# A change to a kernel

A Trainium2 kernel in Tile for eight cores. Each change is traced through the code before it is run; then its result is given, and at the end why.

## The inputs

From the reference program:

~~~python
D_MODEL = 1024
BATCH = 1
SEQ = 512
DEPTH = 1
CHUNK = 64
HEAD_DIM = 64
H_SB = 8
H_CH = 8
W_SB = H_SB * HEAD_DIM
W_CH = H_CH * HEAD_DIM
MIX_WIDTH = W_SB + W_CH
LOOKBACK = 8
BAND = (LOOKBACK + 1) * CHUNK
REL_CLIP = 128
Q_BLOCK = 128
D_FF = 2816
PLE_DIM = 256
EPS = 1e-6
NEG_INF = -1e30
kernel_name = "hybrid_stickbreak_chunkattn_macaron_block"
_drawn_inputs = setup_float32
def setup_float32(seed: int = 0) -> dict:
    key = jax.random.key(0)
    ks = jax.random.split(key, 24)
    f32 = jnp.float32
    def w(k, shape, fan_in):
        return jax.random.normal(k, shape, f32) * (fan_in ** -0.5)
    def gain(k, n):
        return 1.0 + 0.05 * jax.random.normal(k, (DEPTH, n), f32)
    return {
        "x": jax.random.normal(ks[0], (BATCH, SEQ, D_MODEL), f32),
        "p": jax.random.normal(ks[1], (DEPTH, BATCH, SEQ, PLE_DIM), f32),
        "g_ffn1_pre": gain(ks[2], D_MODEL),
        "g_ffn1_post": gain(ks[3], D_MODEL),
        "w_ffn1_gate": w(ks[4], (DEPTH, D_MODEL, D_FF), D_MODEL),
        "w_ffn1_up": w(ks[5], (DEPTH, D_MODEL, D_FF), D_MODEL),
        "w_ffn1_down": w(ks[6], (DEPTH, D_FF, D_MODEL), D_FF),
        "g_mix_pre": gain(ks[7], D_MODEL),
        "g_mix_post": gain(ks[8], D_MODEL),
        "w_in": w(ks[9], (DEPTH, D_MODEL, 3 * MIX_WIDTH), D_MODEL),
        "g_out_sb": gain(ks[10], W_SB),
        "g_out_ch": gain(ks[11], W_CH),
        "rel_bias": 0.02 * jax.random.normal(ks[12], (DEPTH, H_CH, 2 * REL_CLIP + 1), f32),
        "w_out": w(ks[13], (DEPTH, MIX_WIDTH, D_MODEL), MIX_WIDTH),
        "g_ffn2_pre": gain(ks[14], D_MODEL),
        "g_ffn2_post": gain(ks[15], D_MODEL),
        "w_ffn2_gate": w(ks[16], (DEPTH, D_MODEL, D_FF), D_MODEL),
        "w_ffn2_up": w(ks[17], (DEPTH, D_MODEL, D_FF), D_MODEL),
        "w_ffn2_down": w(ks[18], (DEPTH, D_FF, D_MODEL), D_FF),
        "w_ple_proj": w(ks[19], (DEPTH, PLE_DIM, D_MODEL), PLE_DIM),
        "w_ple_gate": w(ks[20], (DEPTH, D_MODEL, D_MODEL), D_MODEL),
        "g_ple_post": gain(ks[21], D_MODEL),
    }
def setup_float32(seed=0):
    import zlib
    import numpy as np
    out = dict(_drawn_inputs(seed))
    spreads = {}
    factors = {'rel_bias': 8.0, 'g_ffn2_pre': 2.837, 'g_ffn2_post': 4.064, 'g_ple_post': 2.999}
    for name, (base, spread) in spreads.items():
        noise = np.random.default_rng([zlib.crc32(name.encode()), seed]).standard_normal(out[name].shape)
        drawn = base * np.exp(spread * noise) if base else spread * noise
        out[name] = __import__('jax').numpy.asarray(drawn.astype(out[name].dtype))
    for name, factor in factors.items():
        out[name] = (out[name] * factor).astype(out[name].dtype)
    return out
def setup_inputs():
    return {k: jnp.asarray(v).astype(jnp.bfloat16) for k, v in setup_float32(0).items()}
~~~

## The kernel

This version passes the check below.

~~~python
import numpy as np
import ml_dtypes
import concourse.bass as bass
from concourse import mybir
BF = mybir.dt.bfloat16
F32 = mybir.dt.float32
A = mybir.ActivationFunctionType
OP = mybir.AluOpType
AX = mybir.AxisListType
ET = mybir.EngineType
ALL8 = ("core_a", "core_b", "hbm")
GROUPS = [list(range(8))]
EPS = 1e-6
NEG = -1e30
def input_shard_spec():
    return {
        "w_ffn1_gate": (None, None, ALL8),
        "w_ffn1_up": (None, None, ALL8),
        "w_ffn1_down": (None, ALL8, None),
        "w_ffn2_gate": (None, None, ALL8),
        "w_ffn2_up": (None, None, ALL8),
        "w_ffn2_down": (None, ALL8, None),
        "rel_bias": (None, ALL8, None),
    }
def _consts():
    p = np.arange(128)
    ident = (p[:, None] == p[None, :]).astype(np.float32)
    sel = np.zeros((128, 2, 32), np.float32)
    for m in range(2):
        for q in range(128):
            sel[q, m, m * 16 + q % 16] = 1.0
    negl = -(p[:, None] >= p[None, :]).astype(np.float32)
    negones = -np.ones((128, 128), np.float32)
    maskneg = np.where(p[:, None] >= p[None, :], NEG, 0.0).astype(np.float32)
    anti = ident[:, ::-1].copy()
    blk2 = (p[:, None] // 64 == np.arange(2)[None, :]).astype(np.float32) / 512.0
    late = np.concatenate([sel.reshape(128, 64), negl, negones, maskneg, anti, blk2], axis=1)
    quad = (p[:, None] % 32 == p[None, :] % 32).astype(np.float32) / 1024.0
    return ident.astype(ml_dtypes.bfloat16), late.astype(ml_dtypes.bfloat16), quad
def kernel(tc, ins, outs):
    nc = tc.nc
    early_np, late_np, quad_np = _consts()
    early_d = nc.inline_tensor(early_np, name="kearly")
    late_d = nc.inline_tensor(late_np, name="klate")
    quad_d = nc.inline_tensor(quad_np, name="kquad")
    brow_d = nc.dram_tensor("bias_row", [1, 640], BF, kind="Internal")
    x = ins["x"][0]
    PE = nc.tensor
    DV = nc.vector
    AC = nc.scalar
    GP = nc.gpsimd
    SP = nc.sync
    def mm(out, lhsT, rhs, start, stop, free=False):
        return PE.matmul(out, lhsT=lhsT, rhs=rhs, start=start, stop=stop, skip_group_check=free)
    with tc.sbuf_pool(name="sb", bufs=1) as sb, tc.sbuf_pool(name="wk", bufs=2) as wk, \
            tc.psum_pool(name="ps", bufs=8) as ps, \
            tc.manual_schedule(engines={ET.PE, ET.Activation, ET.DVE, ET.Pool}):
        def bank(shape=(128, 512), dt=F32):
            return ps.tile(list(shape), dt, name="bank", tag="bank")
        def gate_on(dma, inst):
            tc.add_manual_dep(
                dma.ins, inst.ins.name,
                mybir.DependencyInfo(mybir.DependencyClass.Sync, mybir.DependencyReason.DATA),
                reason="weights after",
            )
        recv = {f: [sb.tile([128, 1024], BF, name=f"recv{f}{m}") for m in range(4)] for f in (1, 2)}
        ua = {f: [[sb.tile([128, 8, 4, 32], BF, name=f"ua{f}{T}{kh}") for kh in range(2)] for T in range(2)] for f in (1, 2)}
        oa = [sb.tile([128, 8, 32], BF, name=f"oa{T}") for T in range(2)]
        og_ = [sb.tile([128, 8, 256], BF, name=f"oall{T}") for T in range(2)]
        shared = [t[:] for f in (1, 2) for t in recv[f]] + [t[:] for f in (1, 2) for l in ua[f] for t in l]
        shared += [t[:] for t in oa] + [t[:] for t in og_]
        dz = sb.tile([128, 512], BF, name="dz")
        DV.memset(dz[:], 0.0)
        tiny = sb.tile([1, 2], F32, name="tiny")
        DV.memset(tiny[:], 0.0)
        mhalf = sb.tile([128, 2], F32, name="mhalf")
        DV.memset(mhalf[:], -0.5)
        brow = sb.tile([1, 640], BF, name="brow")
        DV.memset(brow[:], 0.0)
        def warm(n):
            b = bank()
            for _ in range(n):
                mm(b[:], dz[:, 0:128], dz[:], True, True)
        def table(func):
            AC.activation(tiny[:, 1:2], tiny[:, 0:1], func)
        xt = [sb.tile([128, 1024], BF, name=f"xt{j}") for j in range(4)]
        xperm = x.rearrange("(H s m a) d -> H m s a d", H=2, s=8, m=2, a=16)
        w1g = sb.tile([128, 8, 352], BF, name="w1g", tag="wgate")
        w1u = sb.tile([128, 8, 352], BF, name="w1u", tag="wup")
        gv = ins["w_ffn1_gate"][0].rearrange("(k p) f -> p k f", p=128)
        uv = ins["w_ffn1_up"][0].rearrange("(k p) f -> p k f", p=128)
        early = sb.tile([128, 128], BF, name="early")
        late = sb.tile([128, 578], BF, name="late")
        gst = sb.tile([8, 128], BF, name="gst")
        gst2 = sb.tile([32, 128], BF, name="gst2")
        def grow(q, dst, n, w):
            return q.dma_start(out=dst, in_=ins[n][0].rearrange("(k p) -> k p", p=w))
        def load_half(h):
            c = slice(512 * h, 512 * h + 512)
            for j in range(2):
                SP.dma_start(out=xt[j][:, c], in_=xperm[0, j][:, :, c])
        load_half(0)
        AC.dma_start(out=early[:], in_=early_d[:, :])
        grow(GP, gst[:], "g_ffn1_pre", 128)
        for i, n in enumerate(("g_mix_pre", "g_ffn2_pre")):
            grow(GP, gst2[8 * i:8 * i + 8, :], n, 128)
        grow(GP, gst2[16:24, 0:64], "g_out_sb", 64)
        grow(GP, gst2[16:24, 64:128], "g_out_ch", 64)
        grow(GP, gst2[24:32, :], "g_ffn2_post", 128)
        table(A.Silu)
        AC.dma_start(out=w1g[:, 0:4, :], in_=gv[:, 0:4, :])
        SP.dma_start(out=w1u[:, 0:4, :], in_=uv[:, 0:4, :])
        load_half(1)
        SP.dma_start(out=w1g[:, 4:8, :], in_=gv[:, 4:8, :])
        for j in (2, 3):
            SP.dma_start(out=xt[j][:], in_=xperm[1, j - 2])
        SP.dma_start(out=w1u[:, 4:6, :], in_=uv[:, 4:6, :])
        SP.dma_start(out=w1u[:, 6:8, :], in_=uv[:, 6:8, :])
        ident = early[:, 0:128]
        sel = late[:, 0:64].rearrange("p (m t) -> p m t", m=2)
        negl = late[:, 64:192]
        negones = late[:, 192:320]
        maskneg = late[:, 320:448]
        anti = late[:, 448:576]
        blk2 = late[:, 576:578]
        wd = {f: sb.tile([128, 3, 1024], BF, name=f"w{f}d") for f in (1, 2)}
        def load_down(f, after=None):
            w = ins[f"w_ffn{f}_down"][0]
            ds = [SP.dma_start(out=wd[f][:, 0:2, :], in_=w[0:256, :].rearrange("(k p) d -> p k d", p=128)),
                  SP.dma_start(out=wd[f][0:96, 2, :], in_=w[256:352, :])]
            if after is not None:
                for d in ds:
                    gate_on(d, after)
        load_down(1)
        SP.dma_start(out=late[:], in_=late_d[:, :])
        quad = sb.tile([128, 128], F32, name="quad")
        SP.dma_start(out=quad[:], in_=quad_d[:, :])
        gpost = {}
        pid = SP.partition_id()
        GPOST = ("g_ffn1_post", "g_mix_post", "g_ffn2_post", "g_ple_post")
        xo = [sb.tile([128, 256], BF, name=f"xo{T}") for T in range(2)]
        gp4 = sb.tile([128, 4, 256], BF, name="gp4")
        gpost = {n: gp4[:, i, :] for i, n in enumerate(GPOST)}
        def load_own(T):
            for q in range(4):
                SP.dma_start(out=xo[T][32 * q:32 * q + 32, :],
                             in_=x[bass.ds(pid * 32 + 256 * T, 32), 256 * q:256 * q + 256])
        def load_gain(i, after=None, eng=SP):
            g = ins[GPOST[i]][0]
            for q in range(4):
                d = eng.dma_start(out=gp4[32 * q:32 * q + 32, i, :],
                                 in_=bass.AP(g.tensor, g.offset + 256 * q, [[0, 32], [1, 256]]))
                if after is not None:
                    gate_on(d, after)
        wo = sb.tile([128, 8, 1024], BF, name="wo")
        wov = ins["w_out"][0].rearrange("(h r d) n -> h d r n", h=2, r=8)
        def load_wo(rh, after=None):
            for h in range(2):
                d = SP.dma_start(out=wo[64 * h:64 * h + 64, 4 * rh:4 * rh + 4, :], in_=wov[h, :, 4 * rh:4 * rh + 4, :])
                if after is not None:
                    gate_on(d, after)
        load_own(0)
        win = sb.tile([128, 8, 6, 64], BF, name="win")
        wiv = ins["w_in"][0].rearrange("(k p) (b c) -> p k b c", p=128, b=6)
        def load_win(blocks, after=None):
            for b in blocks:
                d = SP.dma_start(out=win[:, :, (0, 2, 4, 1, 3, 5)[b], :], in_=wiv[:, :, b, bass.ds(pid * 64, 64)])
                if after is not None:
                    gate_on(d, after)
        load_win((0, 1, 3, 4))
        load_own(1)
        rbrow = sb.tile([1, 257], BF, name="rbrow")
        winf = win[:].rearrange("p k b d -> p k (b d)")
        ptok = sb.tile([64, 256], BF, name="ptok")
        for T in range(2):
            SP.dma_start(out=ptok[32 * T:32 * T + 32, :], in_=ins["p"][0, 0][bass.ds(pid * 32 + 256 * T, 32), :])
        gT = sb.tile([128, 40], F32, name="gT")
        xT = sb.tile([128, 8, 512], BF, name="xT")
        warm(5)
        gps = bank((128, 8), BF)
        PE.transpose(gps[:], gst[:], ident[0:8, 0:8])
        def rs_pow(e, name, n=1):
            r = wk.tile([128, n], F32, name=name)
            GP.tensor_tensor(r[:], e, mhalf[:, 0:n], OP.pow)
            return r
        rs = {}
        ssq = [[sb.tile([128, 2], F32, name=f"xss{h}{T}") for h in range(2)] for T in range(2)]
        def sq_half(j, h):
            T, jj = divmod(j, 2)
            if h == 0:
                ja = wk.tile([128, 512], BF, name="xja")
                AC.activation(ja[:], xt[j][:, 0:512], A.Square, scale=1 / 32, accum_out=ssq[T][0][:, jj:jj + 1])
            else:
                jc = wk.tile([128, 512], BF, name="xjc")
                DV.scalar_tensor_tensor(jc[:], xt[j][:, 512:1024], 1 / 1024, xt[j][:, 512:1024], OP.mult, OP.mult,
                                        accum_out=ssq[T][1][:, jj:jj + 1])
        def sq_tile(j):
            sq_half(j, 0)
            sq_half(j, 1)
        def rms(T):
            e = sb.tile([128, 2], F32, name=f"xe{T}")
            DV.scalar_tensor_tensor(e[:], ssq[T][0][:], EPS, ssq[T][1][:], OP.add, OP.add)
            r = rs_pow(e[:], f"xr{T}", n=2)
            for jj in range(2):
                rs[2 * T + jj] = r[:, jj:jj + 1]
        def turn_tile(j, d=None):
            for hh in range(2):
                turn_half(j, hh, d)
        def turn_half(j, hh, d=None, eng=None):
            d = ident if d is None else d
            dst = xT[:, :, 128 * j:128 * j + 128]
            tp = bank((128, 4, 128))
            for k in range(4):
                kk = 4 * hh + k
                mm(tp[:, k, :], xt[j][:, 128 * kk:128 * kk + 128], d, True, True)
            if hh == 0 or eng is DV:
                ks = slice(4 * hh, 4 * hh + 4)
                DV.tensor_tensor(dst[:, ks, :], tp[:], gT[:, ks].unsqueeze(2).to_broadcast([128, 4, 128]), OP.mult)
            else:
                for k in range(4):
                    AC.activation(dst[:, 4 + k, :], tp[:, k, :], A.Copy, scale=gT[:, 4 + k:5 + k])
        ones = sb.tile([128, 128], F32, name="ones")
        GP.memset(ones[:], 1.0)
        rb = sb.tile([128, 512], F32, name="rb")
        def rms_diag(T):
            dgs = []
            for jj in range(2):
                dg = sb.tile([128, 128], F32, name=f"xdg{T}{jj}")
                DV.tensor_scalar(dg[:], ident, rs[2 * T + jj], None, OP.mult)
                dgs.append(dg)
            rdg[T] = dgs
        rdg = {}
        def rms_rows(T):
            b = bank()
            for jj in range(2):
                mm(b[:, 128 * jj:128 * jj + 128], ones[:], rdg[T][jj][:], True, True, free=True)
            DV.tensor_copy(rb[:, 256 * T:256 * T + 256], b[:, 0:256])
        DV.tensor_copy(gT[:, 0:8], gps[:])
        for j in range(2):
            turn_half(j, 0)
        warm(2)
        for j in range(2):
            sq_half(j, 0)
        def second_halves():
            sq_half(0, 1)
            sq_half(1, 1)
            turn_half(0, 1)
            rms(0)
            turn_half(1, 1, eng=DV)
        MT = ((0, 128), (128, 128), (256, 96))
        seqs = {}
        S = {}
        hid = {f: sb.tile([128, 3, 512], BF, name=f"hid{f}", tag="hid") for f in (1, 2)}
        part = [sb.tile([128, 1024], BF, name=f"part{m}", tag=f"part{m}") for m in range(4)]
        gate = {}
        with tc.collective(replica_groups=GROUPS, shared_outs=shared, sems=26) as cc:
            sems = iter(cc.sems)
            def send(dst, src, **pat):
                s = next(sems)
                inc = cc.remote_dma_broadcast_einops(dst, src, remote_sem=s, **pat)
                return s, inc
            def land(token, dst):
                cc.wait_inc(token[0], token[1], acquire=[dst])
            def ffn_up(f, T, rhs_of, wg, wu, mid=None, gate_first=False, done=(2, 0, 1), ev=None, last=True):
                if gate_first:
                    b4 = [bank() for _ in range(4)]
                    gu = lambda m, g: b4[2 * g + m // 2][:, 256 * (m % 2):256 * (m % 2) + 256]
                else:
                    bs = [bank() for _ in MT]
                    gu = lambda m, g: bs[m][:, 256 * g:256 * g + 256]
                sil = {}
                up2 = []
                def evac_silu(m):
                    cn = MT[m][1]
                    sil[m] = wk.tile([128, 256], BF, name="silu")
                    g = gu(m, 0)[0:cn, :]
                    if f == 1 and T == 0:
                        gs = wk.tile([128, 256], F32, name="gs")
                        DV.tensor_tensor(gs[0:cn, :], g, rb[0:cn, 256 * T:256 * T + 256], OP.mult)
                        g = gs[0:cn, :]
                    AC.activation(sil[m][0:cn, :], g, A.Silu)
                    if m == 2 and not gate_first:
                        u2 = wk.tile([128, 256], BF, name="up2")
                        AC.activation(u2[64:96, :], bs[2][96:128, 0:256], A.Copy)
                        for h in range(2):
                            AC.activation(u2[0:64, 128 * h:128 * h + 128], bs[2][64 * h:64 * h + 64, 256:384], A.Copy)
                        up2.append(u2)
                def product(m, p0, p1, t0, t1, b):
                    dst, a = hid[f][p0:p1, m, 256 * T:256 * T + 256], sil[m][p0:p1, t0:t1]
                    if f == 2:
                        dst = dst.rearrange("p (mm s a) -> p s mm a", mm=2, s=8)[:, t0 // 32:t1 // 32]
                        a, b = (z.rearrange("p (s mm a) -> p s mm a", mm=2, a=16) for z in (a, b))
                    else:
                        dst = dst[:, t0:t1]
                    DV.tensor_tensor(dst, a, b, OP.mult)
                def evac_hid(m):
                    if m < 2 or gate_first:
                        cn = MT[m][1]
                        product(m, 0, cn, 0, 256, gu(m, 1)[0:cn, :])
                        return
                    product(2, 0, 96, 0, 256, up2[0][0:96, :])
                def tail_mm(k, g):
                    x = rhs_of(k)
                    if g == 0:
                        for q in range(4):
                            w, c0 = (wg, 256 + 32 * q) if q < 3 else (wu, 320)
                            i = mm(bs[2][32 * q:32 * q + 32, 0:256], w[:, k, c0:c0 + 32], x, k == 0, k == 7, free=True)
                        return i
                    for q in range(4):
                        h, c0 = q // 2, 256 + 32 * (q % 2)
                        xh = x[:, 4 * h:4 * h + 4, :] if len(x.shape) == 3 else x[:, 128 * h:128 * h + 128]
                        i = mm(bs[2][32 * q:32 * q + 32, 256:384], wu[:, k, c0:c0 + 32], xh, False, k == 7, free=True)
                    return i
                seqs[f, T] = done
                if gate_first:
                    order = [(k, m, g) for g in range(2) for k in range(4) for m in range(3)]
                else:
                    order = [(k, m, g) for k in range(4) for m in range(2) for g in range(2)]
                if gate_first:
                    order += [(k, m, 0) for m in done for k in range(4, 8)]
                    order += [(k, m, 1) for k in range(4, 6) for m in done] + [(k, m, 1) for m in done for k in range(6, 8)]
                else:
                    order += [(k, m, g) for m in done for k in range(4 if m < 2 else 0, 8) for g in range(2)]
                if gate_first:
                    S.update(silu=evac_silu, hid=evac_hid)
                for n, (k, m, g) in enumerate(order):
                    c0, cn = MT[m]
                    if m == 2 and not gate_first:
                        i = tail_mm(k, g)
                    else:
                        i = mm(gu(m, g)[0:cn, :], (wg, wu)[g][:, k, c0:c0 + cn], rhs_of(k),
                               k == 0 and (m != 1 if gate_first else g == 0), k == 7, free=True)
                    gate.setdefault((f, T, n // 6), i)
                    if k == 7 and g == 1 and not gate_first:
                        evac_silu(m)
                    if ev is None and not gate_first and (k, g) == ((1, 1) if m == 2 and not gate_first else (5, 1)) and m != done[0]:
                        evac_hid(done[done.index(m) - 1])
                    if n == len(order) - 1 and last and not gate_first:
                        evac_hid(m)
                    for mm_ in (ev or {}).get((n + 1) / 2, ()):
                        evac_hid(mm_)
                    if (n + 1) % 2 == 0 and (n + 1) // 2 / 3 in (mid or {}):
                        for fn in mid[(n + 1) // 2 / 3]:
                            fn()
                if not last:
                    evac_hid(m)
            def ffn_down(f, m, split, mid=None):
                bks = [bank(), bank()]
                def part_mm(h, ks):
                    for k in ks:
                        c0, cn = MT[k]
                        i = mm(bks[h][:], hid[f][0:cn, k, 128 * m:128 * m + 128], wd[f][0:cn, k, 512 * h:512 * h + 512],
                               k == seq[0], k == seq[2])
                        gate.setdefault((f, "down", m), i)
                fresh = m % 2 == 0
                seq = seqs[f, m // 2]
                if fresh:
                    part_mm(0, seq[:2])
                    part_mm(1, seq[:2])
                for fn in (mid or {}).get(-1, ()):
                    fn()
                for h in range(2):
                    b = bks[h]
                    part_mm(h, seq[2:] if fresh else seq)
                    for fn in (mid or {}).get((h, "mm"), ()):
                        fn()
                    c = slice(512 * h, 512 * h + 512)
                    own = rs[m] if f == 1 and m < 2 else None
                    if h == 0 and own is not None:
                        DV.tensor_scalar(part[m][:, c], b[:], own, None, OP.mult)
                    elif h == 0:
                        DV.tensor_copy(part[m][:, c], b[:])
                    else:
                        AC.activation(part[m][:, c], b[:], A.Copy, scale=1.0 if own is None else own)
                    for fn in (mid or {}).get(h, ()):
                        fn()
                    if split or h == 1:
                        c = c if split else slice(0, 1024)
                        land(send(recv[f][m][:, c], part[m][:, c], rearrange="R (S a) c -> S (R a) c"), recv[f][m][:, c])
            def sumsq(src, name, scale=1.0, out=None):
                s = out if out is not None else wk.tile([128, 1], F32, name=name)[:]
                junk = wk.tile([128, 256], BF, name="rjunk")
                AC.activation(junk[:], src, A.Square, scale=scale, accum_out=s)
                return s
            def fold(f, T, cb):
                for j in range(2):
                    for q in range(4):
                        mm(cb[32 * q:32 * q + 32, 0:256], sel[:, j, :], recv[f][2 * T + j][:, 256 * q:256 * q + 256],
                           j == 0, j == 1, free=True)
            def chain(T, src, gp, resid, nm, weight, ssx, hold, first=None, squares=None):
                if first is not None:
                    first()
                n = 1 if ssx is None else 4
                st = wk.tile([128, 4], F32, name="st4")
                t = wk.tile([128, 256], F32, name="pn_t")
                DV.tensor_tensor(t[:], src, gp, OP.mult)
                sumsq(src, "", 1.0 / weight, out=st[:, 0:1])
                if ssx is not None:
                    DV.tensor_scalar(st[:, 3:4], ssx, 256 * EPS, None, OP.add)
                    yield
                    junk2 = wk.tile([128, 256], BF, name="rjunk3")
                    DV.scalar_tensor_tensor(junk2[:], t[:], 2.0, resid, OP.mult, OP.mult, accum_out=st[:, 2:3])
                    if squares is AC:
                        sumsq(t[:], "", out=st[:, 1:2])
                    else:
                        junk3 = wk.tile([128, 256], BF, name="rjunk4")
                        DV.scalar_tensor_tensor(junk3[:], t[:], 1.0, t[:], OP.mult, OP.mult, accum_out=st[:, 1:2])
                yield
                kb = bank((128, 8))
                for q in range(4):
                    mm(kb[32 * q:32 * q + 32, 0:n], quad[:, 32 * q:32 * q + 32], st[:, 0:n], True, True, free=True)
                e = wk.tile([128, 1], F32, name="ne")
                DV.tensor_scalar(e[:], kb[:, 0:1], EPS / weight ** 2, None, OP.add)
                r = rs_pow(e[:], "nr")
                h = sb.tile([128, 256], BF, name=f"{nm}{T}")
                hold["h"] = h
                if ssx is None:
                    DV.scalar_tensor_tensor(h[:], t[:], r[:], resid, OP.mult, OP.add)
                    return
                s3 = wk.tile([128, 3], F32, name="s3")
                DV.tensor_copy(s3[:], kb[:, 1:4])
                r2 = wk.tile([128, 1], F32, name="r2")
                DV.reciprocal(r2[:], e[:])
                d3 = wk.tile([128, 1], F32, name="d3")
                DV.tensor_scalar(d3[:], s3[:, 0:1], r2[:], s3[:, 2:3], OP.mult, OP.add)
                yield
                q = wk.tile([128, 1], F32, name="q2")
                DV.tensor_scalar(q[:], s3[:, 1:2], r[:], d3[:], OP.mult, OP.add)
                rr = rs_pow(q[:], "nr2")
                if squares is AC:
                    yield
                DV.scalar_tensor_tensor(h[:], t[:], r[:], resid, OP.mult, OP.add)
                hold["r"] = rr
                yield
            def turn_h(h, d, cb):
                for j in range(2):
                    mm(cb[:, 256 + 128 * j:384 + 128 * j], h[:, 128 * j:128 * j + 128], d, True, True, free=True)
                return cb[:, 256:512].rearrange("p (j q t) -> p q j t", j=2, q=4)
            def diag(hold, eng=DV):
                hold["d"] = wk.tile([128, 128], BF, name="diag")
                if eng is AC:
                    AC.activation(hold["d"][:], ident, A.Copy, scale=hold["r"][:])
                    return
                DV.tensor_scalar(hold["d"][:], ident, hold["r"][:], None, OP.mult)
            def pre_gather(hold):
                hold["t"] = turn_h(hold["h"], hold["d"][:], hold["cb"])
            def gather(f, T, hold, g0):
                if "t" not in hold:
                    pre_gather(hold)
                pT = hold["t"]
                u = sb.tile([128, 4, 2, 32], BF, name=f"u{f}{T}")
                g = gT[:, g0:g0 + 8].rearrange("p (q j) -> p q j", q=4).unsqueeze(3)
                for kh in range(2):
                    qs = slice(2 * kh, 2 * kh + 2)
                    DV.tensor_tensor(u[:, qs], pT[:, qs], g[:, qs].to_broadcast([128, 2, 2, 32]), OP.mult)
                    land(send(ua[f][T][kh][:].rearrange("p r k t -> p r (k t)"),
                              u[:, qs].rearrange("p q j t -> p (q j t)"), repeat="R p f -> S p R f"), ua[f][T][kh][:])
            def hsq(h, name):
                s = sb.tile([128, 1], F32, name=name)
                return sumsq(h[:], "", out=s[:])
            qT = sb.tile([128, 512], BF, name="qT")
            kT = sb.tile([128, 512], BF, name="kT")
            v = sb.tile([128, 4, 128], BF, name="v")
            def qkv(T):
                qb, kb, vb = bank((128, 256)), bank((128, 256)), bank((128, 256))
                c = slice(256 * T, 256 * T + 256)
                def qk(kh):
                    for k in range(4 * kh, 4 * kh + 4):
                        rhs = ua[1][T][kh][:, :, k % 4, :]
                        i = mm(qb[:], winf[:, k, 0:128], rhs, k == 0, k == 7)
                        gate.setdefault(("qkv", T, kh), i)
                        mm(kb[:], winf[:, k, 128:256], rhs, k == 0, k == 7)
                def vv(kh):
                    for k in range(4 * kh, 4 * kh + 4):
                        for r in range(8):
                            p0 = 32 * (r % 4)
                            c0 = 128 * (r // 4)
                            mm(vb[p0:p0 + 32, c0:c0 + 128], ua[1][T][kh][:, r, k % 4, :], winf[:, k, 256:384],
                               k == 0 and r < 4, k == 7, free=True)
                qk(0)
                yield
                qk(1)
                yield
                AC.activation(qT[:, c], qb[:], A.Copy, scale=0.125)
                if T == 0:
                    DV.tensor_copy(kT[:, c], kb[:])
                else:
                    AC.activation(kT[:, c], kb[:], A.Copy)
                yield
                vv(0)
                yield
                vv(1)
                yield
                DV.tensor_copy(v[:, 2 * T:2 * T + 2, :].rearrange("p a b -> p (a b)"), vb[:])
            btile = sb.tile([128, 512], BF, name="btile")
            class Attention:
                def __init__(self, T):
                    self.T, self.nkt = T, 2 * T + 2
                    self.lo, self.hi = 256 * T, 256 * T + 256
                    self.q0 = {kt: max(self.lo, 128 * kt) for kt in range(self.nkt)}
                    self.qts = (2 * T + 1, 2 * T)
                    self.nmax, self.es, self.P, self.dg, self.pb, self.ptT = {}, {}, {}, {}, {}, {}
                def zreg(self, kt, a=None):
                    a = self.q0[kt] if a is None else a
                    o = 256 * (kt % 2)
                    return self.zb[kt // 2][:, o + a - self.q0[kt]:o + self.hi - self.q0[kt]]
                def sreg(self, t, kt):
                    o = 256 * kt
                    return t[:, o:o + self.hi - self.q0[kt]]
                def width(self, b):
                    return 384 if b == self.T else 512
                def z(self):
                    self.z_sb()
                    self.z_ch()
                def z_sb(self):
                    T, nkt = self.T, self.nkt
                    self.zb = [bank() for _ in range(T + 1)]
                    for kt in reversed(range(nkt)):
                        mm(self.zreg(kt), kT[0:64, 128 * kt:128 * kt + 128], qT[0:64, self.q0[kt]:self.hi],
                           kt % 2 == 1, False, free=True)
                def mask(self):
                    T, nkt = self.T, self.nkt
                    for kt in reversed(range(2 * T, nkt)):
                        mm(self.zreg(kt)[:, 0:128], ident, maskneg, False, True, free=True)
                def z_ch(self):
                    T, qts = self.T, self.qts
                    if T == 0:
                        c = bank()
                        self.creg = {1: c[:, 0:256], 0: c[:, 256:384]}
                    else:
                        self.creg = {qt: bank()[:, 0:128 * qt + 128] for qt in qts}
                    for qt in qts:
                        mm(self.creg[qt], qT[64:128, 128 * qt:128 * qt + 128], kT[64:128, 0:128 * qt + 128],
                           T == 1 or qt == 1, False, free=True)
                def bias(self):
                    for qt in self.qts:
                        mm(self.creg[qt], anti, btile[:, 128 * (3 - qt):512], False, True, free=True)
                def softplus(self):
                    T = self.T
                    self.sp = sb.tile([128, 512 * (T + 1)], BF, name=f"sp{T}")
                    for b in reversed(range(T + 1)):
                        w = self.width(b)
                        AC.activation(self.sp[:, 512 * b:512 * b + w], self.zb[b][:, 0:w], A.Softplus)
                def rowmax(self, qt):
                    self.nmax[qt] = wk.tile([128, 1], F32, name=f"nmax{qt}")
                    DV.tensor_reduce(self.nmax[qt][:], self.creg[qt], AX.X, OP.max, negate=True)
                def rowmax_part(self, qt, h):
                    w = 64 * qt + 64
                    if h == 0:
                        self.nm2 = wk.tile([128, 2], F32, name="nm2")
                    DV.tensor_reduce(self.nm2[:, h:h + 1], self.creg[qt][:, w * h:w * h + w], AX.X, OP.max, negate=True)
                def rowmax_max(self, qt):
                    self.nmax[qt] = wk.tile([128, 1], F32, name=f"nmax{qt}")
                    DV.tensor_tensor(self.nmax[qt][:], self.nm2[:, 0:1], self.nm2[:, 1:2], OP.min)
                def cumsum(self):
                    for kt in reversed(range(self.nkt)):
                        mm(self.zreg(kt), negl, self.sreg(self.sp, kt), False, True, free=True)
                        for kp in range(kt + 1, self.nkt):
                            mm(self.zreg(kt, self.q0[kp]), negones, self.sreg(self.sp, kp), False, True, free=True)
                def exps(self):
                    self.exp_ch()
                    self.exp_sb()
                def exp_ch(self):
                    for qt in self.qts:
                        self.P[qt] = sb.tile([128, 128 * qt + 128], BF, name=f"P{qt}")
                        self.es[qt] = wk.tile([128, 1], F32, name=f"esum{qt}")
                        AC.activation(self.P[qt][:], self.creg[qt], A.Exp, bias=self.nmax[qt][:], accum_out=self.es[qt][:])
                def exp_sb(self):
                    T = self.T
                    self.at = sb.tile([128, 512 * (T + 1)], BF, name=f"at{T}")
                    for b in range(T + 1):
                        w = self.width(b)
                        AC.activation(self.at[:, 512 * b:512 * b + w], self.zb[b][:, 0:w], A.Exp)
                def recip(self, qt):
                    ri = wk.tile([128, 1], F32, name=f"erec{qt}")
                    DV.reciprocal(ri[:], self.es[qt][:])
                    self.dg[qt] = wk.tile([128, 128], BF, name=f"edg{qt}")
                    DV.tensor_scalar(self.dg[qt][:], ident, ri[:], None, OP.mult)
                def pt(self, qt):
                    self.pb[qt] = bank()
                    for kt in range(qt + 1):
                        c = slice(128 * kt, 128 * kt + 128)
                        mm(self.pb[qt][:, c], self.P[qt][:, c], self.dg[qt][:], True, True, free=True)
                def pt_evac(self, qt, eng=None):
                    w = 128 * qt + 128
                    self.ptT[qt] = sb.tile([128, w], BF, name=f"ptT{qt}")
                    if eng is AC:
                        AC.activation(self.ptT[qt][:], self.pb[qt][:, 0:w], A.Copy)
                    else:
                        DV.tensor_copy(self.ptT[qt][:], self.pb[qt][:, 0:w])
                def pv(self):
                    T, nkt = self.T, self.nkt
                    ob = bank((128, 256))
                    for kt in range(nkt):
                        mm(ob[0:64, self.q0[kt] - self.lo:256], v[:, kt, 0:64], self.sreg(self.at, kt), kt == 0, kt == nkt - 1,
                           free=True)
                    n = 0
                    for qt in self.qts:
                        for kt in range(qt + 1):
                            c = 128 * qt - self.lo
                            mm(ob[64:128, c:c + 128], v[:, kt, 64:128], self.ptT[qt][:, 128 * kt:128 * kt + 128],
                               n == 0, kt == qt, free=True)
                            n += 1
                    osb = sb.tile([128, 256], BF, name=f"osb{T}")
                    DV.tensor_copy(osb[:], ob[:])
                    land(send(oa[T][:], osb[:].rearrange("p (s t) -> p s t", s=8), rearrange="R p S t -> S p R t"), oa[T][:])
            def w_out(T, hold, stat_at):
                sq = sb.tile([128, 8, 32], BF, name=f"osq{T}")
                AC.activation(sq[:], oa[T][:], A.Square)
                og = sb.tile([128, 8, 32], BF, name=f"og{T}")
                DV.tensor_tensor(og[:], oa[T][:], gT[:, 24:32].unsqueeze(2).to_broadcast([128, 8, 32]), OP.mult)
                ssr = sb.tile([128, 32], BF, name=f"ssr{T}")
                with nc.allow_low_precision("eight squares, averaged over 512"):
                    DV.tensor_reduce(ssr[:], sq[:].rearrange("p r t -> p t r"), AX.X, OP.add)
                cb = bank()
                Fs = (cb, bank())
                stb = bank((128, 8))
                ors = {}
                def stats():
                    for q in range(4):
                        mm(stb[32 * q:32 * q + 32, 0:2], ssr[:], blk2, True, True, free=True)
                    e2 = wk.tile([128, 2], F32, name="one")
                    DV.tensor_scalar(e2[:], stb[:, 0:2], EPS, None, OP.add)
                    for e in (1, 0):
                        ors[e] = rs_pow(e2[:, e:e + 1], f"onr{e}")
                for r in range(8):
                    if r == stat_at:
                        stats()
                    for q in range(4):
                        for e in range(2):
                            i = mm(Fs[e][32 * q:32 * q + 32, 0:256], og[64 * e:64 * e + 64, r, :],
                                   wo[64 * e:64 * e + 64, r, 256 * q:256 * q + 256], r == 0, r == 7, free=True)
                    gate.setdefault(f"wo{T}", i)
                fb = wk.tile([128, 256], F32, name="fb")
                AC.activation(fb[:], Fs[1][:, 0:256], A.Copy, scale=ors[1][:])
                f2 = wk.tile([128, 256], F32, name="f2")
                DV.scalar_tensor_tensor(f2[:], cb[:, 0:256], ors[0][:], fb[:], OP.mult, OP.add)
                hold["f"], hold["cb"] = f2, cb
            H1 = [{}, {}]
            H2 = [{}, {}]
            H3 = [{}, {}]
            def adv(g):
                return lambda: next(g, None)
            xss = [None, None]
            def chain1(T):
                cb = bank()
                H1[T]["cb"] = cb
                return chain(T, cb[:, 0:256], gpost["g_ffn1_post"], xo[T][:], "h1", 0.5, xss[T], H1[T],
                             first=lambda: fold(1, T, cb))
            def late_chain(make):
                box = []
                def step():
                    if not box:
                        box.append(make())
                    next(box[0], None)
                return step
            def setup():
                gps2 = bank((128, 32), BF)
                PE.transpose(gps2[:], gst2[:], ident[0:32, 0:32])
                DV.tensor_copy(gT[:, 8:40], gps2[:])
                for T in range(2):
                    xss[T] = hsq(xo[T], f"xoss{T}")
            wp = sb.tile([128, 2, 1024], BF, name="wp")
            pTs = sb.tile([128, 2, 64], BF, name="pTs")
            proj = sb.tile([128, 512], F32, name="proj")
            def turn_p():
                ppT = bank((128, 2, 64), BF)
                for k in range(2):
                    PE.transpose(ppT[:, k, :], ptok[:, 128 * k:128 * k + 128], ident[0:64, 0:64])
                DV.tensor_copy(pTs[:], ppT[:])
            def ple_proj_mm():
                S["pb"] = pb = bank()
                for T in range(2):
                    for k in range(2):
                        for q in range(4):
                            mm(pb[32 * q:32 * q + 32, 256 * T:256 * T + 256], pTs[:, k, 32 * T:32 * T + 32],
                               wp[:, k, 256 * q:256 * q + 256], T == 0 and k == 0, k == 1, free=True)
            def ple_proj_evac():
                AC.activation(proj[:], S["pb"][:], A.Copy)
            def bias_row():
                DV.tensor_scalar(brow[:, 0:384], brow[:, 0:384], rbrow[:, 256:257], None, OP.add)
                rv = rbrow[:, 1:256]
                DV.tensor_copy(brow[:, 384:639], bass.AP(rv.tensor, rv.offset + 254, [rv.ap[0], [-1, 255]]))
            def pool_loads():
                load_gain(0, eng=GP)
                GP.dma_start(out=rbrow[:], in_=ins["rel_bias"][0])
            xd = {}
            def scaled_diags():
                for j in (2, 3):
                    xd[j] = sb.tile([128, 128], BF, name=f"xd{j}")
                    DV.tensor_scalar(xd[j][:], ident, rs[j], None, OP.mult)
            def turns():
                for j in (2, 3):
                    turn_tile(j, xd[j][:])
            ffn_up(1, 0, lambda k: xT[:, k, 0:256], w1g, w1u,
                   {6 / 3: [second_halves], 7 / 3: [lambda: sq_tile(2), lambda: rms_diag(0), lambda: sq_tile(3)], 8 / 3: [lambda: rms(1), pool_loads],
                    17 / 3: [lambda: rms_rows(0), lambda: S["silu"](0)],
                    18 / 3: [lambda: S["silu"](1), scaled_diags], 19 / 3: [lambda: S["silu"](2)], 8: [lambda: [S["hid"](m) for m in range(3)], turns]}, gate_first=True, done=(0, 1, 2))
            ffn_down(1, 0, False)
            ffn_down(1, 1, False)
            c1A = late_chain(lambda: chain1(0))
            ffn_up(1, 1, lambda k: xT[:, k, 256:512], w1g, w1u,
                   {4 / 3: [lambda: load_win((2, 5), gate[(1, 1, 1)]), lambda: load_wo(0, gate[(1, 1, 1)])], 1: [setup], 7 / 3: [bias_row], 8 / 3: [c1A, c1A], 16 / 3: [c1A], 17 / 3: [c1A],
                    20 / 3: [lambda: diag(H1[0])], 8: [lambda: gather(1, 0, H1[0], 8)]},
                   ev={19: [2], 23: [0]}, last=False)
            SP.dma_start(out=brow_d[:, :], in_=brow[:])
            SP.dma_start(out=btile[:], in_=bass.AP(brow_d, 0, [[1, 128], [1, 512]]))
            for i in (1, 2, 3):
                load_gain(i, gate[(1, 1, 4)])
            ffn_down(1, 2, False)
            ffn_down(1, 3, True)
            table(A.Softplus)
            DV.memset(btile[64:128, 448:512], NEG)
            qkvA = qkv(0)
            next(qkvA)
            next(qkvA)
            c1B = late_chain(lambda: chain1(1))
            next(qkvA)
            c1B()
            load_wo(1, gate[("qkv", 0, 0)])
            attA = Attention(0)
            attA.z_sb()
            attA.z_ch()
            attA.mask()
            attA.softplus()
            c1B()
            attA.bias()
            next(qkvA)
            attA.rowmax(1)
            attA.rowmax(0)
            c1B()
            next(qkvA)
            next(qkvA, None)
            attA.cumsum()
            c1B()
            attA.exps()
            warm(4)
            attA.recip(1)
            diag(H1[1])
            pre_gather(H1[1])
            attA.pt(1)
            attA.recip(0)
            gather(1, 1, H1[1], 8)
            attA.pt(0)
            attA.pt_evac(1)
            attA.pt_evac(0)
            warm(1)
            attA.pv()
            turn_p()
            warm(1)
            h1ss = [hsq(H1[T]["h"], f"h1ss{T}") for T in range(2)]
            table(A.Softplus)
            qkvB = qkv(1)
            next(qkvB)
            w_out(0, H2[0], 2)
            next(qkvB)
            w2g = sb.tile([128, 8, 352], BF, name="w2g", tag="wgate")
            w2u = sb.tile([128, 8, 352], BF, name="w2u", tag="wup")
            gate_on(SP.dma_start(out=w2g[:], in_=ins["w_ffn2_gate"][0].rearrange("(k p) f -> p k f", p=128)), gate[("qkv", 1, 0)])
            gate_on(SP.dma_start(out=w2u[:], in_=ins["w_ffn2_up"][0].rearrange("(k p) f -> p k f", p=128)), gate[("qkv", 1, 0)])
            gate_on(SP.dma_start(out=wp[:], in_=ins["w_ple_proj"][0].rearrange("(k p) n -> p k n", p=128)), gate[("qkv", 1, 0)])
            def chain2(T):
                return chain(T, H2[T]["f"][:], gpost["g_mix_post"], H1[T]["h"][:], "h2", 1.0, h1ss[T], H2[T],
                             squares=AC if T else DV)
            c2A = chain2(0)
            attB = Attention(1)
            next(qkvB)
            next(c2A)
            next(c2A)
            next(qkvB)
            attB.z_sb()
            attB.z_ch()
            attB.mask()
            attB.softplus()
            next(c2A)
            attB.bias()
            next(c2A)
            attB.rowmax_part(3, 0)
            next(qkvB)
            attB.cumsum()
            diag(H2[0])
            attB.rowmax_part(3, 1)
            attB.rowmax_max(3)
            gather(2, 0, H2[0], 16)
            ple_proj_mm()
            attB.rowmax(2)
            attB.exp_ch()
            attB.exp_sb()
            attB.recip(3)
            next(qkvB, None)
            attB.pt(3)
            attB.recip(2)
            attB.pt_evac(3)
            attB.pt(2)
            ple_proj_evac()
            attB.pt_evac(2)
            table(A.Silu)
            def wout_B():
                w_out(1, H2[1], 2)
                S["c2B"] = chain2(1)
                next(S["c2B"])
                next(S["c2B"])
            def step2B():
                next(S["c2B"])
            ffn_up(2, 0, lambda k: ua[2][0][k // 4][:, :, k % 4, :], w2g, w2u,
                   {2 / 3: [attB.pv], 9 / 3: [wout_B], 19 / 3: [step2B], 21 / 3: [step2B], 23 / 3: [step2B]},
                   ev={20: [2], 22: [0]})
            load_down(2, gate[(2, 0, 2)])
            ffn_down(2, 0, False, {-1: [lambda: diag(H2[1]), lambda: gather(2, 1, H2[1], 16)]})
            ffn_down(2, 1, False)
            wg = sb.tile([128, 8, 1024], BF, name="wg")
            def load_wg(h, after):
                gate_on(SP.dma_start(
                    out=wg[:, 2 * h:2 * h + 2, :],
                    in_=ins["w_ple_gate"][0, 256 * h:256 * h + 256, :].rearrange("(k p) n -> p k n", p=128)), after)
            load_wg(0, gate["wo1"])
            def chain3(T):
                cb = bank()
                H3[T]["cb"] = cb
                return chain(T, cb[:, 0:256], gpost["g_ffn2_post"], H2[T]["h"][:], "h3", 0.5, None, H3[T],
                             first=lambda: fold(2, T, cb))
            def gate_mm(gt, lhs, ks):
                for k in ks:
                    for q in range(4):
                        mm(gt[32 * q:32 * q + 32, :], lhs[:, k, :], wg[:, k, 256 * q:256 * q + 256], k == 0, k == 7, free=True)
            def ple_e(T, th, c=slice(0, 256), ss=None, eng=AC):
                e = S.setdefault(("e", T), wk.tile([128, 256], F32, name="e"))
                DV.scalar_tensor_tensor(e[:, c], th[:, c], 1.0, proj[:, 256 * T:256 * T + 256][:, c], OP.add, OP.mult)
                if eng is AC:
                    junk = wk.tile([128, 256], BF, name="rjunk")
                    AC.activation(junk[:, c], e[:, c], A.Square, accum_out=ss)
                else:
                    junk = wk.tile([128, 256], BF, name="rjunk3")
                    DV.scalar_tensor_tensor(junk[:, c], e[:, c], 1.0, e[:, c], OP.mult, OP.mult, accum_out=ss)
                return e
            def ple_scale(e):
                t = wk.tile([128, 256], F32, name="et")
                DV.tensor_tensor(t[:], e[:], gpost["g_ple_post"], OP.mult)
                return t
            def quad_mm(out, ss, start=True):
                for q in range(4):
                    mm(out[32 * q:32 * q + 32, 0:1], quad[:, 32 * q:32 * q + 32], ss, start, True, free=True)
            def ple_rms(rbk):
                ee = wk.tile([128, 1], F32, name="ne")
                DV.tensor_scalar(ee[:], rbk[:, 0:1], 4 * EPS, None, OP.add)
                return rs_pow(ee[:], "nr")
            def ple_out(T, t, r, h3):
                o = sb.tile([128, 256], BF, name=f"o{T}")
                DV.scalar_tensor_tensor(o[:], t[:], r[:], h3[:], OP.mult, OP.add)
                ov = outs[0][0, 256 * T:256 * T + 256, :].rearrange("(r t) (q c) -> q t r c", r=8, q=4)
                w = (64, 32)[T]
                for qq in range(128 // w):
                    p = slice(w * qq, w * qq + w)
                    land(send(og_[T][p], o[p, :], repeat="R p f -> S p R f"), og_[T][p])
                for q in range(4):
                    eng = SP
                    eng.dma_start(out=ov[q], in_=og_[T][32 * q:32 * q + 32])
            def ple_first():
                cb = H3[0]["cb"]
                h3 = H3[0]["h"]
                pT = turn_h(h3, ident, cb)
                h3T = sb.tile([128, 8, 32], BF, name="h3T0")
                DV.tensor_copy(h3T[:].rearrange("p (q j) t -> p q j t", q=4), pT)
                yield
                gt = bank((128, 256))
                gate_mm(gt, h3T, range(8))
                th = wk.tile([128, 256], F32, name="th")
                AC.activation(th[:], gt[:], A.Tanh, scale=0.5)
                yield
                ss = wk.tile([128, 1], F32, name="ess")
                e = ple_e(0, th, ss=ss[:])
                yield
                rbk = bank((128, 8))
                quad_mm(rbk, ss[:])
                t = ple_scale(e)
                r = ple_rms(rbk)
                yield
                ple_out(0, t, r, h3)
                yield
            def ple_resid():
                hb = bank()
                pT = turn_h(H2[1]["h"], ident, hb)
                h2T = sb.tile([128, 8, 32], BF, name="h2T")
                DV.tensor_copy(h2T[:].rearrange("p (q j) t -> p q j t", q=4), pT)
                yield
                gt = bank((128, 256))
                gate_mm(gt, h2T, range(8))
                AC.activation(hg[:], gt[:], A.Copy)
            def ple_last(hg):
                cb = bank((128, 256))
                fb = [bank((128, 4, 32)), bank((128, 4, 32))]
                tT = sb.tile([128, 8, 32], BF, name="tT")
                gc = gT[:, 32:40].unsqueeze(2)
                def fold_T(j, kh):
                    for k in range(4):
                        kk = 4 * kh + k
                        mm(fb[kh][:, k, :], recv[2][2 + j][:, 128 * kk:128 * kk + 128], sel[:, j, :],
                           j == 0 and k == 0, j == 1, free=True)
                def fold_j(j, qs):
                    for q in qs:
                        mm(cb[32 * q:32 * q + 32, :], sel[:, j, :], recv[2][2 + j][:, 256 * q:256 * q + 256],
                           j == 0, j == 1, free=True)
                def turned(kh):
                    ks = slice(4 * kh, 4 * kh + 4)
                    DV.tensor_tensor(tT[:, ks, :], fb[kh][:], gc[:, ks].to_broadcast([128, 4, 32]), OP.mult)
                fold_j(0, range(4))
                fold_T(0, 0)
                fold_T(0, 1)
                fold_T(1, 0)
                turned(0)
                pA()
                fold_j(1, (0, 1))
                fold_j(1, (2, 3))
                ss = sumsq(cb[:], "rss", 2.0)
                fold_T(1, 1)
                turned(1)
                gt = bank((128, 256))
                gate_mm(gt, tT, range(4))
                kb = bank((128, 8))
                quad_mm(kb, ss)
                gate_mm(gt, tT, range(4, 8))
                r = ple_rms(kb)
                t = wk.tile([128, 256], F32, name="pn_t")
                DV.tensor_tensor(t[:], cb[:], gpost["g_ffn2_post"], OP.mult)
                lg = sb.tile([128, 256], F32, name="lg")
                th = wk.tile([128, 256], F32, name="th")
                halves = (slice(0, 128), slice(128, 256))
                for c in halves:
                    DV.scalar_tensor_tensor(lg[:, c], gt[:, c], r[:], hg[:, c], OP.mult, OP.add)
                    AC.activation(th[:, c], lg[:, c], A.Tanh, scale=0.5)
                warm(5)
                ss2 = wk.tile([128, 2], F32, name="ess2")
                rbk = bank((128, 8))
                for i, c in enumerate(halves):
                    e = ple_e(1, th, c, ss2[:, i:i + 1], (AC, DV)[i])
                    for q in range(4):
                        mm(rbk[32 * q:32 * q + 32, 0:1], quad[:, 32 * q:32 * q + 32], ss2[:, i:i + 1], i == 0, i == 1, free=True)
                h3 = sb.tile([128, 256], BF, name="h31")
                DV.scalar_tensor_tensor(h3[:], t[:], r[:], H2[1]["h"][:], OP.mult, OP.add)
                r2 = ple_rms(rbk)
                t2 = ple_scale(e)
                ple_out(1, t2, r2, h3)
            hg = sb.tile([128, 256], F32, name="hg")
            pR = late_chain(ple_resid)
            c3A = late_chain(lambda: chain3(0))
            pA = late_chain(ple_first)
            ffn_up(2, 1, lambda k: ua[2][1][k // 4][:, :, k % 4, :], w2g, w2u,
                   {1 / 3: [lambda: [load_wg(h, gate[(2, 1, 0)]) for h in (1, 2, 3)]], 8 / 3: [pR], 4: [c3A], 17 / 3: [c3A], 23 / 3: [pA]})
            ffn_down(2, 2, False, {-1: [pA]})
            pA()
            ffn_down(2, 3, True)
            pR()
            pA()
            ple_last(hg)
~~~

## The check

Each version is built for the chip and then run in the instruction-level simulator with its race detector on. The run must end, and the outputs must be finite and agree with the reference within bounds. A version can fail by a data race, a semaphore race, a deadlock, NaN or inf, wrong values, a read of memory that it has not written, or a refusal by the build. The simulator fills memory that was never written with NaN and refuses most reads of bytes that still belong to an earlier tile. Tile gives a tile its slot at its first write; tiles of one tag take their slots in the order in which the code first writes them, while other ready work may be reordered; a deadlock over slots is found when the kernel is built. The race detector takes semaphore waits and drains, with what follows from them, as order. Queue order serves between TensorE's matmuls and transposes, except in the row-tile case below; on another engine it does not order a compute instruction's write after an earlier compute instruction's read, whatever the distance. It also counts as data races, when nothing orders them, two engines on one PSUM bank and 32-partition quadrant, reads included; two matmuls from different row tiles of one tiling mode into one bank and quadrant; and two Pool instructions in which different Q7 cores both read or both write the same 16 partitions, the cores being counted from each operand's start partition. A wait on an engine's compute instruction covers its earlier compute instructions. Most reads of SBUF or PSUM bytes last written under another tensor's name are refused, padding included.

## Change 1, to the kernel above

~~~diff
--- before.py
+++ after.py
@@ -923,6 +923,8 @@
                 t = wk.tile([128, 256], F32, name="pn_t")
                 DV.tensor_tensor(t[:], cb[:], gpost["g_ffn2_post"], OP.mult)
                 lg = sb.tile([128, 256], F32, name="lg")
+                h3 = sb.tile([128, 256], BF, name="h31")
+                GP.scalar_tensor_tensor(h3[:], t[:], r[:], H2[1]["h"][:], OP.mult, OP.add)
                 th = wk.tile([128, 256], F32, name="th")
                 halves = (slice(0, 128), slice(128, 256))
                 for c in halves:
@@ -935,8 +937,6 @@
                     e = ple_e(1, th, c, ss2[:, i:i + 1], (AC, DV)[i])
                     for q in range(4):
                         mm(rbk[32 * q:32 * q + 32, 0:1], quad[:, 32 * q:32 * q + 32], ss2[:, i:i + 1], i == 0, i == 1, free=True)
-                h3 = sb.tile([128, 256], BF, name="h31")
-                DV.scalar_tensor_tensor(h3[:], t[:], r[:], H2[1]["h"][:], OP.mult, OP.add)
                 r2 = ple_rms(rbk)
                 t2 = ple_scale(e)
                 ple_out(1, t2, r2, h3)
~~~

### Trace

1. The diff has two hunks, both in `ple_last`.
 - Hunk one adds `h3 = sb.tile([128, 256], BF, name="h31")` and a `GP.scalar_tensor_tensor` over `t`, `r` and `H2[1]["h"]`, after `lg` is named and before the `halves` loop.
 - Hunk two removes the same tile and the same arithmetic from Vector, after the `ple_e` loop. No bank, shape, index or remote semaphore changes.

2. Is each operand reachable from the Pool engine? `t` is `wk.tile([128, 256], F32, name="pn_t")`, `r` is the [128, 1] tile returned by `rs_pow`, `H2[1]["h"]` is `sb.tile([128, 256], BF, name="h21")`, and `h3` comes from `sb`. All four are SBUF. The Trainium skill's PSUM page says GpSimd cannot touch PSUM; the PSUM operand `cb` is read by the Vector product that makes `t`, which is unmoved. Shapes agree at 128 by 256, with one scalar per partition.

3. Is the operation itself accepted on Pool? The kernel already issues two-input `GP.tensor_tensor(..., OP.pow)`, but no printed line issues `scalar_tensor_tensor` there. The skill calls Pool slower for elementwise work and names no ban on this form. Multiply and add with an fp32 pointer scalar and bf16 output are ordinary arithmetic, and no transcendental or accumulator output is asked for. This remains a residual doubt about the builder; no printed line makes it a refusal.

4. Who writes each byte before the new read?
 - `r = ple_rms(kb)`: Vector writes `ee`, then Pool writes the `nr` tile.
 - `DV.tensor_tensor(t[:], cb[:], ...)` precedes the new line.
 - `H2[1]["h"]` was written by the second mix chain; `ple_resid` has already read it, through `turn_h`.
 - `h31` is written whole here, 128 by 256, before `ple_out` reads it.
 No unwritten byte is read.

5. Pool reads `r` directly after Pool wrote it. Can different Q7 cores collide? Both operands start at partition 0 and span 128, so core k serves 16k to 16k+15 in each: core 0 has 0..15, core 3 has 48..63, core 7 has 112..127. The reader of each partition is the core that wrote it. Tile also tracks the read-after-write on `r` and emits the wait. The next Pool instruction, the `pow` of `r2`, reads `ee` and `mhalf` and writes another `nr` slot, again on matching partitions.

6. Do pool slots alter? Tag `nr` in `wk` has two buffers. In `ple_last`, `r` takes one and `r2` the other. `ple_first` runs its `ple_rms` under `pA()` before `r` or earlier, and its `ple_out` reader is on Vector. Thus `r` is not displaced by `r2`. `r` is still read by the two Vector `lg` operations as well. For `pn_t`, `t` is the last allocation, so no later writer contends. `h31` has its own tag with one buffer, used once: `chain3` is made only for T=0 and names `h30`. It was allocated before too, so space does not grow.

7. Could the queue order form a cycle under `manual_schedule`, which lists Pool? Pool order is now `pow` for `r`, the new operation, `pow` for `r2`. The new operation waits on Vector's `t`, which waits on `cb`, its gain and earlier Vector work. `r2` waits on `ee`, which waits on `rbk`, made from `ss2` through `lg` and `th`. None of these needs `h3`. Vector's order is `t`, `lg` halves, `ple_e`, `ee`, `et`, then `o`; only `o` needs `h3`. Every edge points forward in program order.

8. Which waits leave with the removed line? Vector produced `h3` just before `ple_out`. Now `DV.scalar_tensor_tensor(o[:], t2[:], r2[:], h3[:], ...)` reads a Pool product. Tile's access history orders it across engines. `r2` comes from a later Pool instruction, whose wait covers the earlier one too. While Pool reads `t` and `r`, Vector reads `r` and writes `lg`, `e`, junk, `ss2`, `ee` and `et`, all distinct buffers, so no overwrite follows the Pool read.

9. Are the values unchanged? The formula is `t*r + h` as before, with fp32 inputs computed in fp32 and one rounding to bf16. `r` is first-norm scale in both placements, because `r2` has a separate name. Port sharing with Vector affects time only.

10. Weighing: the riskiest new access is Vector's read of `h3` in `ple_out`, closed by Tile's tracked dependence and by the wait on `r2`. No fault was found; the residue is whether the builder takes this opcode on Pool. The forecast is a pass, with a build refusal as the main alternative.

Verdict before the run: it passes the check (chance of passing: 80 in 100).

### Result

The version was refused by the build.

~~~text
ValueError: I-1789: Engine Pool is invalid for TensorScalarPtr instruction. Must be DVE. A scalar_tensor_tensor runs only on the Vector engine (DVE), and the compiler refuses the program. Use nc.vector.scalar_tensor_tensor
~~~

## Trying a fix

The message names engine Pool, the instruction TensorScalarPtr and DVE as the only engine that may run it. The added line `GP.scalar_tensor_tensor(h3[:], t[:], r[:], H2[1]["h"][:], OP.mult, OP.add)` is the only such call on `GP`; every other printed `scalar_tensor_tensor` is on `DV`. Step 3 left this as a doubt and did not count it as a refusal. The build stops before any order or value is judged. A repair that keeps the residual add on Pool has to form `t*r + h` there, at the same early place, from an instruction that Pool takes. `rs_pow` already builds with `GP.tensor_tensor`, so a multiply by `r` broadcast over 256 columns and then an add will serve. A Pool `tensor_scalar` with pointer `r` might be the same refused instruction. Nothing else reads `t`, so the product can stay in it.

~~~diff
--- before.py
+++ after.py
@@ -925,5 +925,6 @@
                 lg = sb.tile([128, 256], F32, name="lg")
                 h3 = sb.tile([128, 256], BF, name="h31")
-                GP.scalar_tensor_tensor(h3[:], t[:], r[:], H2[1]["h"][:], OP.mult, OP.add)
+                GP.tensor_tensor(t[:], t[:], r[:].to_broadcast([128, 256]), OP.mult)
+                GP.tensor_tensor(h3[:], t[:], H2[1]["h"][:], OP.add)
                 th = wk.tile([128, 256], F32, name="th")
                 halves = (slice(0, 128), slice(128, 256))
~~~

Both Pool instructions use the tensor_tensor form that already builds, read only SBUF, and start every operand at partition 0, so each Q7 core keeps its own partitions. Tile orders the write of `t` before the add, and `h3` before `o`. No tile or space is added, and the product stays fp32. The remaining risks are the broadcast of `r[:]` from one column, the in-place product and the mixed dtypes of the add on Pool; all seem small. Chance of passing: 88 in 100.

The patched version passed the check.

The run confirms that the build takes both Pool instructions, with the broadcast of `r[:]`, the product in place in `t` and the mixed dtypes of the add, and that order and values pass; it was not run on a chip. The patch cures the fault and keeps the residual add on Pool at its early place. It gives up the single fused instruction and the old contents of `t`, which nothing later reads.

## Why change 1 failed

The message is the source of the rule: a `scalar_tensor_tensor` runs only on the Vector engine, whatever its arithmetic, operand memory, shapes or order. The pair of engine and opcode is enough for the refusal, so it does not depend on the schedule. Before the change the line was issued on `DV`, and Pool's printed compute work was only `GP.memset` and the `GP.tensor_tensor` with `OP.pow` in `rs_pow`.

On a chip. The build refuses this version, so no program exists and nothing reaches a chip.

The trace in hindsight. Step 3 went wrong. It asked the right question and noted that "no printed line issues `scalar_tensor_tensor` there", then set the doubt aside because it had met no ban and because multiply and add are "ordinary arithmetic". Legality belongs to the instruction on its engine, as the patched version shows: the same multiply and add build on Pool as two `tensor_tensor` instructions. The contrast between the `DV` and `GP` calls was printed; it points to the refusal without proving it.

Step 9 speaks of "fp32 inputs", but `H2[1]["h"]` is a bf16 tile, as the kernel's `h = sb.tile([128, 256], BF, name=f"{nm}{T}")` shows; its conclusion that the formula is unchanged stands. Step 10 named the refusal as the main alternative.

To carry over. When a change moves an instruction to another engine, check that this exact instruction, not just its arithmetic or its operands' memory, is accepted there: `scalar_tensor_tensor` is Vector only, while the plain `tensor_tensor` multiply and add of the patch also run on Pool.
